# A change to a kernel

A Trainium2 kernel in raw Bass. Each change is traced through the code before it is run; then its result is given, and at the end why.

## The inputs

From the reference program:

~~~python
D_MODEL = 1024
BATCH = 1
SEQ = 1024
DEPTH = 1
D_MIX = D_MODEL
D_RWKV = D_MIX // 2
D_CONV = D_MIX - D_RWKV
HEAD_DIM = 64
N_RWKV_HEADS = D_RWKV // HEAD_DIM
N_CONV_GROUPS = D_CONV // HEAD_DIM
W_LORA = 32
A_LORA = 32
V_LORA = 32
G_LORA = 96
CONV_WIDTH = 31
FFN_CONV_WIDTH = 3
D_FF = 2816
GLU_COLS = 2 * D_CONV
RWKV_COLS = 3 * D_RWKV + W_LORA + A_LORA + G_LORA
COLS_FIRST = GLU_COLS + RWKV_COLS
COLS_REST = COLS_FIRST + V_LORA
RMS_EPS = 1e-6
LN_EPS = 1e-5
GN_EPS = 64e-5
CHUNK = 64
N_META = 16
PAD = CHUNK - N_META
A_KDIM = 128
A_HEADS = D_MODEL // A_KDIM
A_FDIM = A_HEADS * A_KDIM
A_WIDTH = D_MODEL // 2
A_VDIM = A_WIDTH // A_HEADS
POOL_WINDOWS = (2, 4, 8, 16)
B_GROUPS = 4
B_WIDTH = D_MODEL // 2
B_GDIM = B_WIDTH // B_GROUPS
N_BRANCH = 2
SPLITS = (A_FDIM, 2 * A_FDIM, 2 * A_FDIM + A_WIDTH, 2 * A_FDIM + 2 * A_WIDTH,
          2 * A_FDIM + 2 * A_WIDTH + B_WIDTH, 2 * A_FDIM + 2 * A_WIDTH + B_WIDTH + D_MODEL)
CONV_W = 3
EPS = 1e-6
def setup_inputs(seed=0):
    out = dict(first_inputs(seed))
    for name, value in second_inputs(seed + 1).items():
        if name != "x":
            out[name + "_2"] = value
    return out
def setup_inputs(seed=0):
    import zlib
    import numpy as np
    out = dict(_drawn_inputs(seed))
    spreads = {}
    factors = {'decay_up': 3.453,
     'lnx_b': 8.0,
     'cconv_b': 4.359,
     'cln_b': 8.0,
     'ffn_conv_b': 6.46,
     'meta_tokens_2': 4.113,
     'lb_logits_2': 3.359,
     'norm1_g_2': 2.817,
     'b_f_2': 8.0,
     'head_norm_g_2': 5.998,
     'conv_b_2': 64.0,
     'pool_scale_2': 2.812,
     'norm2_g_2': 8.0}
    for name, (base, spread) in spreads.items():
        noise = np.random.default_rng([zlib.crc32(name.encode()), seed]).standard_normal(out[name].shape)
        drawn = base * np.exp(spread * noise) if base else spread * noise
        out[name] = __import__('jax').numpy.asarray(drawn.astype(out[name].dtype))
    for name, factor in factors.items():
        out[name] = (out[name] * factor).astype(out[name].dtype)
    return out
~~~

## The kernel

This version passes the check below. Parts that the changes do not touch are left out, as marked.

~~~python
import itertools
from collections import namedtuple
from contextlib import ExitStack
import concourse.bass as bass
from concourse import mybir
import numpy as np
ALU = mybir.AluOpType
ACT = mybir.ActivationFunctionType
AX = mybir.AxisListType
F32 = mybir.dt.float32
F32R = mybir.dt.float32r
P = 128
T = 1024
D = 1024
KD = D // P
NT = T // P
# ... lines 17 to 24 left out
H = 8
# ... lines 26 to 50 left out
PIECES, FIRST, ROWS = param_rows()
# ... lines 52 to 80 left out
        self.sem, self.names, self.before, self.turn, self.next = sem, list(names), list(names), len(names), 0
    def order(self, names):
        self.before, self.names = self.names, list(names)
    def fill(self, eng, j, names):
        assert self.next == len(names)
        self.skip(eng, j, self.turn - len(names))
    def start(self, eng):
        eng.sem_inc(self.sem, self.turn)
    def skip(self, eng, j, n):
        eng.wait_ge(self.sem, (j + 1) * self.turn + self.next)
        eng.sem_inc(self.sem, n)
        self.next = (self.next + n) % self.turn
    def by(self, instruction, name):
        assert self.names[self.next] == name, (self.names[self.next], name)
        self.next = (self.next + 1) % self.turn
        instruction.then_inc(self.sem, 1)
    def wait(self, eng, j, name, back=0):
        names = self.before if back else self.names
        eng.wait_ge(self.sem, (j + 1 - back) * self.turn + names.index(name) + 1)
# ... lines 100 to 113 left out
class Scope:
    used = []
    def __init__(self, nc, tag, side="left", at=None):
        self.nc, self.tag, self.side, self.at, self.ctx = nc, tag, side, at, ExitStack()
# ... lines 118 to 121 left out
    def sb(self, name, shape, dt=F32):
        if self.at is None:
            return self.ctx.enter_context(self.nc.sbuf_tensor(f"{self.tag}_{name}", shape, dt, side=self.side))
# ... lines 125 to 127 left out
    def ps(self, name, shape, dt=F32):
        return self.ctx.enter_context(self.nc.psum_tensor(f"{self.tag}_{name}", shape, dt))
# ... lines 130 to 299 left out
        self.raw = s.sb("w_raw", [P, KD, P])
# ... lines 301 to 303 left out
        self.landed = [s.sem(f"w_landed{e}") for e in range(2)]
# ... lines 305 to 311 left out
    def load(self, sp, n, slot, src, first=False):
# ... lines 313 to 317 left out
    def split_hi(self, nc, act, n, turn, slot, m=P, first=False):
        act.wait_ge(self.landed[slot], 16 * (turn + 1))
        if not first:
            act.wait_ge(self.product_ready, n - 1)
        nc.scalar.activation(self.hi[:, slot, :, 0:m], self.raw_of(n, m), ACT.Copy).then_inc(
            self.hi_ready, 1)
    def split_lo(self, eng, tensor_tensor, n, slot, m=P):
        eng.wait_ge(self.hi_ready, n + 1)
        tensor_tensor(self.lo[:, slot, :, 0:m], self.raw_of(n, m),
                                self.hi[:, slot, :, 0:m], ALU.subtract).then_inc(self.lo_ready, 1)
# ... lines 328 to 335 left out
def first_projections(nc, ins, table, col_mu, col_landed, hi, lo, c, rkv, low, conv, projected, quarter0):
# ... lines 337 to 342 left out
    with Scope(nc, "proj1", at=WEIGHTS1) as s:
# ... lines 344 to 393 left out
        def scalar(act):
# ... lines 395 to 407 left out
            def seed(f):
                act.wait_ge(st.psum_free, 2 * f + 2)
                column, bias = FIRST["cconv_w"] + f, FIRST["cconv_b"] + f
                nc.scalar.activation(conv[:, f, :], c[:, f, 0:T], ACT.Identity, scale=table[:, column:column + 1],
                                     bias=table[:, bias:bias + 1]).then_inc(projected.seeded, 1)
# ... lines 413 to 428 left out
        def vector(dve):
            def split_lo(n):
                st.split_lo(dve, nc.vector.tensor_tensor, n, n % 2, rows(n))
            def shift(n):
                kind, j, m = order[n - GLU]
                dst = rkv[:, j, :] if kind == "rkv" else low[0:m, j, :]
                column = j if kind == "rkv" else 12 + j
# ... lines 436 to 444 left out
            taps = first_taps(nc, dve, table, c, conv, projected)
# ... lines 446 to 468 left out
def first_taps(nc, dve, table, c, conv, projected):
    todo = iter([(f, t) for f in range(4) for t in range(min(f, 1), CONVW)])
    def taps(n):
        for f, t in itertools.islice(todo, n):
            column = FIRST["cconv_w"] + 4 * t + f
            if t == 0:
                bias = FIRST["cconv_b"] + f
# ... lines 476 to 484 left out
RAWS = 3
EARLY = 4
# ... lines 487 to 521 left out
def early_wout_buffers(nc, w, hi, lo, rkv, conv):
    def at(offset, name, dt=F32R):
        return Scope(nc, "wout1", at=offset).sb(name, [P, D], dt)
    raw = [at(offset, f"raw{e}", F32) for e, offset in enumerate(WOUT1_SLOTS[2 * EARLY:])]
# ... lines 526 to 530 left out
def recurrence1(nc, ins, consts, table, ident, rkv, low, c, conv, projected, wout):
    place = quarter_pieces()
    CONSTS_LANDED = 16 * 8
    with Scope(nc, "rec1") as s:
# ... lines 535 to 553 left out
        slots = [WEIGHTS1 + n * KD * P * 4 for n in range(7)]
        lba, xt, lm1, xx, lm0, kk, tt = (at(slots[n]).sb(name, shape) for n, (name, shape) in enumerate((
# ... lines 556 to 731 left out
        def scalar_pieces(act):
# ... lines 733 to 760 left out
            def key_scale(q):
# ... lines 762 to 766 left out
                for pair in range(PAIRS):
                    last = activation(kf[:, pair_cols(pair)], a[:, pair_cols(pair)], ACT.Identity, scale=col("k_a", pair),
                                      bias=keep[:, pair:pair + 1])
# ... lines 770 to 816 left out
            def gains(q):
                for h in range(2):
                    await_taken(act, f"yx{h}", q)
                    for pair in (2 * h, 2 * h + 1):
                        last = activation(sqd[:, pair_cols(pair)], sqd[:, pair_cols(pair)], ACT.Identity,
                                          scale=col("lnx_g", pair), bias=col("lnx_b", pair))
# ... lines 823 to 1568 left out
def project_and_norm(nc, tag, w, hi, lo, x, ident, gain, x_src, following, post_gain=None, x_dst=None,
# ... lines 1570 to 1575 left out
    with Scope(nc, tag, at=WOUT1_REST if early else STAGE) as s:
        if mixed:
# ... lines 1578 to 1580 left out
            raw = [raws.sb(f"raw{e}", [P, D]) for e in range(RAWS)]
            normed = Scope(nc, tag, at=WOUT2_NORMED).sb("normed", [P, 2, D])
            s.at = WOUT2_REST
        else:
            w_hi, w_lo = ([t[order.index(k)][:] for k in range(KD)] for t in (early.w_hi, early.w_lo))
            raw = early.raw
# ... lines 1587 to 1636 left out
        def sync(sp):
            if mixed:
                sp.wait_ge(mixed.o_lo_ready, KD // 2)
            for n in range(done + RAWS if early else 0, KD):
                if n >= RAWS:
                    sp.wait_ge(w_lo_ready, n - RAWS + 1 - done)
                sp.dma_start(raw[n % RAWS][:], w[order[n] * P:(order[n] + 1) * P, :]).then_inc(raw_landed[n % RAWS], 16)
# ... lines 1644 to 1671 left out
        def gpsimd(pool):
            for n in range(done, KD):
# ... lines 1674 to 1679 left out
                nc.gpsimd.tensor_tensor(w_lo[k], raw[n % RAWS][:], w_hi[k], ALU.subtract).then_inc(w_lo_ready, 1)
# ... lines 1681 to 1750 left out
        def scalar(act):
            def statistics(i, src, scratch, col, sums_sem, std_sem):
# ... lines 1753 to 1756 left out
                nc.scalar.activation(std[0:m, col:col + 1], sums[0:m, col:col + 1], ACT.Sqrt, scale=1.0 / D,
                                     bias=eps[0:m, :]).then_inc(std_sem, 1)
# ... lines 1759 to 1789 left out
        def vector(dve):
# ... lines 1791 to 1796 left out
            def split(i):
                dve.wait_ge(hi_ready, i + 1)
                vec.tensor_tensor(lo[:, :, columns(i)], turned_of(i)[:, :, 0:rows(i)], hi[:, :, columns(i)].bitcast(F32),
                                  ALU.subtract).then_inc(lo_ready, 1)
# ... lines 1801 to 1803 left out
            if early:
                for n, k in enumerate(order[done:]):
                    dve.wait_ge(src_hi_ready, n + 1)
                    vec.tensor_tensor(lo[:, k, :], early.sources[k], hi[:, k, :].bitcast(F32), ALU.subtract).then_inc(
# ... lines 1808 to 1851 left out
def feed_forward(nc, tag, ins, table, ident, hi, lo, f, second, post_gain, out_dst, x_src=None, gain=None, meta_src=None,
# ... lines 1853 to 1855 left out
    taps, bias = (FIRST["conv_w_2"], FIRST["conv_b_2"]) if second else (FIRST["ffn_conv_w"], FIRST["ffn_conv_b"])
    wide = F1 // P if second else 2 * F1 // P
    groups = F1 // P
    c0 = META if second else 0
    ctx = 2 if second else 0
    func = ACT.Silu if second else ACT.Gelu_apprx_tanh
    half = KD // 2
    DOWN = [f"down{t}" for t in range(2 * NT)]
# ... lines 1864 to 1876 stand in the diff
        low = Scope(nc, tag, at=LOW)
        r03 = slot.sb("r03", [P, 2, half, P])
# ... lines 1879 to 1882 left out
        S1 = low.sb("S1", [P, half, P])[:]
# ... lines 1884 to 1888 left out
        hid_hi, hid_lo = (s.sb(n, [P, 2, T], F32R) for n in ("hid_hi", "hid_lo"))
        y = s.sb("y", [P, 3 * SPAN] if second else [P, 2, T])
        ug, uu = s.sb("ug", [P, ctx + T]), s.sb("uu", [P, T])
# ... lines 1892 to 1894 left out
        R11, R12, R21, R22 = r03[:, 0], r03[:, 1], r12[:, 0], r12[:, 1]
        slots = [(w03[0][:, 0], w03[1][:, 0]), (w12[0][:, 0], w12[1][:, 0]), (w12[0][:, 1], w12[1][:, 1]),
                 (w03[0][:, 1], w03[1][:, 1])]
        y0 = y[:, 0:T] if second else y[:, 0, :]
        staged = uu[:] if second else y[:, 1, :]
# ... lines 1900 to 1905 left out
        d_raw, xbuf = room[:, 0:2, last_half], room[:, 2, last_half]
# ... lines 1907 to 1910 left out
        bank_b, bank_c = out[1][:, 0, :], out[0][:, 2 if second else 1, :]
# ... lines 1912 to 1931 left out
        late_turned = [] if second else [acc[:, b:b + 2, :].rearrange("p a b -> p (a b)").rearrange("p (k m) -> p k m", k=KD)
                                         for b in (2, 0)]
# ... lines 1934 to 1939 stand in the diff
        hid20 = [T2_[:, e].rearrange("p k m -> p (k m)").rearrange("p (a b) -> p a b", a=2) for e in range(2)]
        last_w = [t[:, e].rearrange("p k m -> p (k m)").rearrange("p (a b) -> p a b", a=2)
# ... lines 1942 to 1945 left out
        spare = ug[:, 0:D]
        normed = y
        landed = {n: s.sem(f"landed{n}") for n in ("11", "12", "21", "22")}
# ... lines 1949 to 1952 left out
        A = Made(s.sem("scalar_made"), act_names)
        V = Made(s.sem("vector_made"), dve_names)
        M = Made(s.sem("tensor_made"), pe_names)
        G = Made(s.sem("pool_made"), pool_names)
# ... lines 1957 to 1965 left out
        if second:
            drained, stored = s.sem("drained"), s.sem("stored")
        else:
            drained, stored, x_ready, lo_ready = join.drained, join.stored, join.x_ready, join.lo_ready
# ... lines 1970 to 1975 left out
        def orders(act_order, pool_order, pe_order, dve_order):
            for made, names in ((A, act_order), (G, pool_order), (M, pe_order), (V, dve_order)):
                made.order(names)
        def turns(eng, turn):
            orders(act_first, pool_first, pe_names, dve_names)
            orders(act_names, pool_names, pe_names, dve_names)
            turn(1, 1, True, first=True)
            orders(act_names, pool_names, pe_names, dve_names)
            turn(2, 0, True)
            with eng.Fori(0, (ALONE - 2) // 2) as h:
# ... lines 1986 to 1991 stand in the diff
        def new_columns(n):
            return slice(META + (n - 1) * P, META + n * P) if n else slice(0, META)
        def new_rows(n):
            return P if n else META
        def load_block(sp, g, name):
            c, k0, dst = {"11": (0, 0, R11), "12": (0, 512, R12), "21": (F1, 0, R21), "22": (F1, 512, R22)}[name]
            sp.dma_start(dst, up[k0:k0 + 512, bass.ds(g * P + c, P)].rearrange("(k p) m -> p k m", p=P)).then_inc(
                landed[name], 16)
# ... lines 2000 to 2009 left out
        def sync(sp):
            def turn(g, par, has_down, first=False, last=False):
# ... lines 2012 to 2015 left out
                if has_down:
                    G.wait(sp, j, "dlo")
                    sp.sem_inc(cleared, 1)
                    load_down(sp, g)
                if not last:
# ... lines 2021 to 2034 stand in the diff
            load_block(sp, 1, "11")
            load_block(sp, 1, "12")
# ... lines 2037 to 2039 left out
            orders(act_first, pool_first, pe_names, dve_names)
            G.wait(sp, 0, "S4")
# ... lines 2042 to 2051 stand in the diff
            sp.wait_ge(last_lo_ready, 2)
            load_last(sp, LAST)
            M.wait(sp, j, "P4")
# ... lines 2055 to 2073 left out
        def plain_split_lo(pool, n):
# ... lines 2075 to 2078 left out
            w, raw = plain_operands(n)
            nc.gpsimd.tensor_tensor(w[1][:], raw[:], w[0][:], ALU.subtract).then_inc(plain_lo, 1)
# ... lines 2081 to 2100 left out
        def t_split_lo(eng, tensor_tensor, t, name, sem):
            eng.wait_ge(t_hi_ready, HI_ORDER.index((t, name)) + 1)
            tensor_tensor(t_part(t, name, 1), t_raw_of(t, name), t_part(t, name, 0).bitcast(F32), ALU.subtract).then_inc(
# ... lines 2104 to 2137 left out
        def gpsimd(pool):
            tt = nc.gpsimd.tensor_tensor
            def split_lo(j, name, slot_, raw, back=0):
                A.wait(pool, j, f"hi_{name}")
                G.by(tt(slots[slot_][1], raw, slots[slot_][0], ALU.subtract), f"lo_{name}")
            def next_group(g, j):
                split_lo(j, "P2", 3, R12)
                pool.wait_ge(landed["21"], (g + 2) * 16)
                pool.wait_ge(landed["22"], (g + 2) * 16)
                G.by(tt(S1, R21, R22, ALU.add), "S1")
                pool.wait_ge(landed["11"], (g + 2) * 16)
                G.wait(pool, j, "S1")
                G.by(tt(R21, R11, R21, ALU.subtract), "S3")
                split_lo(j, "P1", 0, R11)
                G.wait(pool, j, "lo_P1")
# ... lines 2153 to 2170 stand in the diff
            plain_split_lo(pool, 1)
            for t, name in POOL_LO[4:7]:
                t_split_lo(pool, tt, t, name, t_pool_lo)
            pool.wait_ge(t_pool_lo, 7)
            orders(act_first, pool_first, pe_names, dve_names)
            G.start(pool)
            G.skip(pool, 0, 4)
            split_lo(0, "P1", 0, R11)
            for block in ("21", "22", "11"):
                pool.wait_ge(landed[block], 2 * 16)
            G.by(tt(S1, R21, R22, ALU.add), "S1")
            G.wait(pool, 0, "S1")
# ... lines 2183 to 2188 left out
            G.wait(pool, 0, "lo_P2")
            G.by(tt(R12, R12, R11, ALU.subtract), "S4")
            turns(pool, turn)
            for n in range(4):
                pool.wait_ge(last_hi_ready, n + 1)
                if n % 2:
                    tt(last_w[n][:, 1, :], r12_flat, last_w[n][:, 0, :], ALU.subtract).then_inc(last_lo_ready, 1)
                else:
                    tt(last_w[n][:, 1, :].rearrange("p (a b) -> p a b", a=2), d_raw,
                       last_w[n][:, 0, :].rearrange("p (a b) -> p a b", a=2), ALU.subtract).then_inc(last_lo_ready, 1)
# ... lines 2199 to 2228 left out
        def tensor(pe):
# ... lines 2230 to 2245 left out
            def down_tile(par, t):
                i, h = t // 2, t % 2
                for part, (a, b) in enumerate(((hid_hi, d_hi), (hid_lo, d_hi), (hid_hi, d_lo))):
                    mm = nc.tensor.matmul(accs[t % len(accs)], a[:, par, i * P:(i + 1) * P], b[:, h, :],
                                          start=part == 0, stop=part == 2)
                return mm
            def turn(g, par, has_down, first=False, last=False):
# ... lines 2253 to 2259 stand in the diff
                        if first:
                            pe.wait_ge(plain_hid_lo, 1)
                        else:
                            V.wait(pe, j, "hid_lo")
                    for t in range(4 * chunk, 4 * chunk + 4):
                        if t >= len(accs):
                            V.wait(pe, j, f"down{t - len(accs)}")
                        elif t == 0:
                            V.wait(pe, j, DOWN[-1], back=1)
                        M.by(down_tile(1 - par, t), f"down{t}")
                G.wait(pe, j, "lo_P1", back=1)
                A.wait(pe, j, "c11", back=1)
# ... lines 2272 to 2274 left out
                G.wait(pe, j, "lo_P6", back=1)
                V.wait(pe, j, "c21", back=1)
# ... lines 2277 to 2280 left out
                G.wait(pe, j, "lo_P5", back=1)
                V.wait(pe, j, "c12", back=1)
                if first:
                    wait_block(pe, "T1")
                M.by(block_product(2, block_t(T1), [bank_c], True), "P5")
                G.wait(pe, j, "lo_P2", back=1)
                A.wait(pe, j, "x")
                M.by(gate_product(3, half, False), "P2")
                downs(0)
                G.wait(pe, j, "lo_P7")
                V.wait(pe, j, "u2")
                if first:
# ... lines 2293 to 2322 stand in the diff
                if n >= 2:
                    pe.wait_ge(lo_ready, n - 1)
# ... lines 2325 to 2329 left out
            M.start(pe)
# ... lines 2331 to 2335 left out
            orders(act_first, pool_first, pe_names, dve_names)
            M.skip(pe, 0, len(pe_names))
            turns(pe, turn)
            j = turn_of(LAST)
            for k in range(4):
                pe.wait_ge(last_lo_ready, k + 1)
                if k == 3:
# ... lines 2343 to 2350 stand in the diff
            if second:
                V.wait(pe, j, "c21")
# ... lines 2353 to 2360 stand in the diff
                last_product(i)
                turn_tile(i - 1)
            pe.wait_ge(drained, NT - 1)
# ... lines 2364 to 2370 left out
        def plain_split_hi(act, n):
            for name in (("21", "22") if n % 2 else ("11", "12")):
                act.wait_ge(landed[name], 16 * (n // 2 + 1))
            if n:
                act.wait_ge(t_pool_lo, 2)
            w, raw = plain_operands(n)
            nc.scalar.activation(w[0][:], raw[:], ACT.Copy).then_inc(plain_hi, 1)
        def first_hi(act):
            plain_split_hi(act, 0)
        def scalar(act):
            activation = nc.scalar.activation
            def column(g, at, e):
                return table[:, bass.ds(g + (at + e * (F1 // P)), 1)]
            def statistics(n, src, scratch, col, sums_sem, std_sem):
# ... lines 2385 to 2387 left out
                activation(std[0:m, col:col + 1], sums[0:m, col:col + 1], ACT.Sqrt, scale=1.0 / D,
                           bias=eps[0:m, :]).then_inc(std_sem, 1)
            def post_statistics(i):
                act.wait_ge(drained, i + 1)
# ... lines 2392 to 2395 left out
            def split_tile(n):
                act.wait_ge(turned_ready, n + 1)
                activation(new_hi[:, :, new_columns(n)], turned[(n + 1) % 2][:, :, 0:new_rows(n)], ACT.Copy).then_inc(
                    hi_ready, 1)
            def plain_conv(n):
# ... lines 2401 to 2410 left out
                activation(dst, src, ACT.Identity, scale=column(g, taps + 2 * wide, e), bias=column(g, bias, e)).then_inc(
# ... lines 2412 to 2416 left out
            def plain_hidden_hi(g):
# ... lines 2418 to 2422 left out
                activation(hid_hi[:, g % 2, :], staged, ACT.Copy).then_inc(plain_hid_hi, 1)
            def last_split(n):
                if n % 2:
                    act.wait_ge(last_landed, 16 * (n // 2 + 1))
                    src = r12_flat
                else:
                    act.wait_ge(d_landed, 16 * (LAST - 2 + n // 2))
                    src = d_raw
                dst = last_w[n][:, 0, :]
                activation(dst if n % 2 else dst.rearrange("p (a b) -> p a b", a=2), src, ACT.Copy).then_inc(
                    last_hi_ready, 1)
            def turn(g, par, has_down, first=False, last=False):
                j = turn_of(g)
                def split_hi(name, slot_, raw):
                    A.by(activation(slots[slot_][0], raw, ACT.Copy), f"hi_{name}")
                if has_down:
# ... lines 2439 to 2446 stand in the diff
                M.wait(act, j, "P1")
                G.wait(act, j, "S3", back=1)
                split_hi("P7", 0, R21)
                if first:
                    A.skip(act, j, 1)
                else:
                    V.wait(act, j, "hid")
                    M.wait(act, j, "P6")
                    dst = hid20[0][:, 0, :] if last else hid_hi[:, 1 - par, :]
                    A.by(activation(dst, staged, ACT.Copy), "hid_hi")
                M.wait(act, j, "P6")
                G.wait(act, j, "S4", back=1)
                split_hi("P3", 1, R12)
                M.wait(act, j, "P5")
                act.wait_ge(landed["22"], (g + 1) * 16)
                split_hi("P4", 2, R22)
                if last:
                    last_split(0)
                M.wait(act, j, "P2")
                V.wait(act, j, "tapgb", back=1)
                if first:
                    act.wait_ge(t_dve_lo, len(DVE_LO))
                if second:
                    activation(ug[:, 0:2], flat[0][:, 0:2], ACT.Copy)
# ... lines 2471 to 2508 stand in the diff
                t_split_hi(act, t, name)
            act.wait_ge(t_pool_lo, 6)
# ... lines 2511 to 2514 left out
            orders(act_first, pool_first, pe_names, dve_names)
            A.start(act)
            A.skip(act, 0, 7)
            for name, slot_, raw, block in (("P1", 0, R11, "11"), ("P2", 3, R12, "12")):
                act.wait_ge(landed[block], 2 * 16)
# ... lines 2520 to 2526 left out
            G.wait(act, 0, "S2")
# ... lines 2528 to 2530 left out
            A.skip(act, 0, 2 if second else 3)
# ... lines 2532 to 2536 left out
            j = turn_of(LAST)
            if not second:
# ... lines 2539 to 2547 stand in the diff
                return
            split_tile(0)
            following.first_hi(act)
# ... lines 2551 to 2560 left out
            for i in range(4, NT):
                post_statistics(i)
                split_tile(i - 1)
                tile_statistics(i)
            split_tile(NT - 1)
            split_tile(NT)
        def vector(dve):
            vec = nc.vector
            def column(g, at, e):
# ... lines 2570 to 2576 stand in the diff
                vec.reciprocal(inv[0:m, col:col + 1], std[0:m, col:col + 1]).then_inc(inv_sem, 1)
                dve.wait_ge(inv_sem, n + 1)
            def scale(i):
# ... lines 2580 to 2594 left out
            def split_tile(n):
                dve.wait_ge(hi_ready, n + 1)
                cols = new_columns(n)
                vec.tensor_tensor(new_lo[:, :, cols], turned[(n + 1) % 2][:, :, 0:new_rows(n)], new_hi[:, :, cols].bitcast(F32),
                                  ALU.subtract).then_inc(lo_ready, 1)
# ... lines 2600 to 2616 left out
            def plain_hidden(g):
                dve.wait_ge(plain_g, g + 1)
                if second:
# ... lines 2620 to 2624 left out
                    vec.tensor_tensor(staged[:, at:T], flat[1][:, at:T], y[:, 2 * SPAN:3 * SPAN], ALU.mult).then_inc(
# ... lines 2626 to 2628 left out
                else:
                    dve.wait_ge(plain_tap, 2 * g + 2)
                    vec.tensor_tensor(staged, staged, y[:, 0, :], ALU.mult).then_inc(plain_hid, 1)
            def plain_hidden_lo(g):
                dve.wait_ge(plain_hid_hi, g + 1)
                vec.tensor_tensor(hid_lo[:, g % 2, :], staged, hid_hi[:, g % 2, :].bitcast(F32), ALU.subtract).then_inc(
                    plain_hid_lo, 1)
            def add_down(t):
                dst = f[:, t // 2, (t % 2) * 512:(t % 2) * 512 + 512]
# ... lines 2638 to 2646 stand in the diff
                        V.by(add_down(t), f"down{t}")
                def tap(dst, src, e, back, name):
                    at = taps + (2 - back) * wide
                    if second:
                        V.by(vec.scalar_tensor_tensor(dst, src[:, 2 - back:2 - back + T], column(g, at, e), dst, ALU.mult,
                                                      ALU.add), name)
                    else:
                        V.by(vec.scalar_tensor_tensor(dst[:, back:T], src[:, 0:T - back], column(g, at, e), dst[:, back:T],
# ... lines 2655 to 2657 left out
                else:
                    A.wait(dve, j, "gelu", back=1)
                    V.wait(dve, j, "c21" if second else "tapub", back=1)
                    V.by(vec.tensor_tensor(staged, staged, y0, ALU.mult), "hid")
                M.wait(dve, j, "P6")
                A.wait(dve, j, "x")
                late = ug[:, ctx + 512:ctx + T]
                if first:
                    dve.wait_ge(t_dve_lo, len(DVE_LO))
                V.by(vec.tensor_tensor(late, bank_b, xbuf, ALU.add), "u2")
                if first:
                    V.skip(dve, j, 1)
                else:
                    A.wait(dve, j, "hid_hi")
# ... lines 2672 to 2690 stand in the diff
                downs(9, 10)
# ... lines 2692 to 2699 stand in the diff
                    tap(staged, uu, 1, 1, "tapua")
                downs(14)
                if not second:
# ... lines 2703 to 2708 stand in the diff
            V.skip(dve, 0, len(dve_names))
            for t, name in DVE_LO[0:4]:
                t_split_lo(dve, vec.tensor_tensor, t, name, t_dve_lo)
# ... lines 2712 to 2727 left out
            A.wait(dve, j, "gelu")
            V.wait(dve, j, "c21" if second else "tapub")
            vec.tensor_tensor(staged, staged, y0, ALU.mult).then_inc(last_hid, 1)
# ... lines 2731 to 2734 left out
            vec.tensor_tensor(hid20[1][:, 1, :], staged, hid20[1][:, 0, :].bitcast(F32), ALU.subtract).then_inc(
# ... lines 2736 to 2742 left out
            split_tile(0)
            last_drain(0)
            last_drain(1)
            scale(0)
            residual(0)
            scale(1)
            residual(1)
            normalise(1)
# ... lines 2751 to 2761 stand in the diff
            split_tile(NT)
    beginning = FirstUp(first_load, second_load, first_hi, first_lo, first_dense, second_dense, early_hi, early_lo,
                        token_sums, summed, t_step, late_turned)
# ... lines 2765 to 2770 left out
UNITS = 4
UNIT = 2 * P
# ... lines 2773 to 2811 left out
def mixer2(nc, ins, consts, table, ident, hi, lo, proj, oa, ob, join, branch):
    w = ins["w_in_2"][0]
    place = mixer_pieces()
    slots = H * UNITS
# ... lines 2816 to 2818 left out
    with Scope(nc, "mix2", at=STAGE) as s:
        slot = Scope(nc, "mix2", at=SLOT)
        raw = slot.sb("raw", [P, KD, P])
        kt = s.sb("kt", [P, 2, 2, P])
        S = s.sb("S", [P, 2, N])
# ... lines 2824 to 2840 left out
        wide = UNIT + TAIL2
# ... lines 2842 to 2911 left out
        def load_raw(sp, n):
            blk = BLOCKS2[n]
            sp.dma_start(raw[:], w[:, blk * P:(blk + 1) * P].rearrange("(k p) m -> p k m", p=P)).then_inc(raw_landed, 16)
# ... lines 2915 to 2934 left out
        def gpsimd(pool):
            tt = nc.gpsimd.tensor_tensor
            def weight_lo(n):
                pool.wait_ge(hi_ready, n + 1)
                tt(w_lo[n % 2][:], raw[:], w_hi[n % 2][:], ALU.subtract).then_inc(lo_ready, 1)
            def distances(u, l):
# ... lines 2941 to 2953 left out
                tt(d4[:, :, 1, :], a4[:, :, 1, :], ref, ALU.subtract).then_inc(d_ready, 1)
# ... lines 2955 to 2989 left out
        def scalar(act):
# ... lines 2991 to 3032 left out
            def activate_head(h):
                await_block_taken(act, FS + h)
                await_block_taken(act, QS + h)
                activation(sf[:, h % 2, :], sf[:, h % 2, :], ACT.Sigmoid,
                           bias=table[:, FIRST["b_f_2"] + h:FIRST["b_f_2"] + h + 1])
# ... lines 3038 to 3381 left out
        def tensor(pe):
# ... lines 3383 to 3468 left out
            def sums_of(j):
# ... lines 3470 to 3532 left out
def branch_buffers(nc):
    def at(offset, name, shape, dt=F32):
        return Scope(nc, "branch", at=offset).sb(name, shape, dt)
    raw = [at(a, f"raw{e}", [P, KD, P]) for e, a in enumerate((108544, 182528))]
# ... lines 3537 to 3542 left out
def branches(nc, ins, buffers, proj, oa_full, mix_hi, mix_lo, s):
    w = [ins["w_branch_a_2"][0], ins["w_branch_b_2"][0]]
    raw, w_hi, w_lo, gates, oa, ob = buffers
# ... lines 3546 to 3615 left out
        vec = nc.vector
# ... lines 3617 to 3647 left out
        second = [blk2.sb(n, [P, KD, T2P], F32R)[:, :, 0:T2] for n in ("hi", "lo")]
# ... lines 3649 to 3720 left out
~~~

## The check

Each version is built for the chip and then run in the instruction-level simulator with its race detector on. The run must end, and the outputs must be finite and agree with the reference within bounds. A version can fail by a data race, a semaphore race, a deadlock, NaN or inf, wrong values, a read of memory that it has not written, or a refusal by the build. The simulator fills memory that was never written with NaN and refuses most reads of bytes that still belong to an earlier tile. The race detector takes semaphore waits and drains, with what follows from them, as order. Queue order serves between TensorE's matmuls and transposes, except in the row-tile case below; on another engine it does not order a compute instruction's write after an earlier compute instruction's read, whatever the distance. It also counts as data races, when nothing orders them, two engines on one PSUM bank and 32-partition quadrant, reads included; two matmuls from different row tiles of one tiling mode into one bank and quadrant; and two Pool instructions in which different Q7 cores both read or both write the same 16 partitions, the cores being counted from each operand's start partition. A wait on an engine's compute instruction covers its earlier compute instructions. Most reads of SBUF or PSUM bytes last written under another tensor's name are refused, padding included.

## Change 1, to the kernel above

~~~diff
--- before.py
+++ after.py
@@ -1864,13 +1864,21 @@
     CHUNKS = [DOWN[0:4], DOWN[4:8], DOWN[8:12], DOWN[12:16]]
     act_names = ["dhi", "x", "hi_P7", "hid_hi", "hi_P3", "hi_P4", "c11", "hi_P2", "hi_P1", "hi_P6", "convg", "gelu", "hi_P5"]
     pool_names = ["dlo", "lo_P7", "lo_P3", "lo_P4", "lo_P2", "S1", "S3", "lo_P1", "S2", "S4", "lo_P6", "lo_P5"]
-    dve_names = ["hid", "u2", "hid_lo"] + CHUNKS[0] + ["u3", "c22"] + CHUNKS[1] + ["c12", "down8", "tapga", "down9",
+    dve_names = ["hid", "u2", "hid_lo", "s5"] + CHUNKS[0] + ["c22"] + CHUNKS[1] + ["c12", "down8", "tapga", "down9",
                  "down10", "tapgb", "down11", "c21", "down12", "down13"]
     if second:
         dve_names += ["down14", "down15"]
     else:
         act_names += ["convu"]
         dve_names += ["tapua", "down14", "tapub", "down15"]
+    dve_alone = ["hid", "u2", "hid_lo", "lo_P3", "lo_P4", "s5", "c22", "c12", "c21", "tapga", "tapgb"]
+    act_alone = ["x", "hi_P7", "hid_hi", "hi_P3", "hi_P4", "c11", "hi_P2", "hi_P1", "convg", "hi_P6", "hi_P5"]
+    pool_alone = ["lo_P7", "S1", "S3", "lo_P1", "S2", "lo_P6", "lo_P5", "lo_P2", "S4"]
+    pe_alone = ["P1", "P6", "P5", "P2", "P7", "P3", "P4"]
+    if not second:
+        dve_alone += ["tapua", "tapub"]
+        act_alone += ["convu"]
+    act_alone += ["gelu"]
     pe_names = ["P1", "P6", "P5", "P2"] + CHUNKS[0] + ["P7"] + CHUNKS[1] + ["P3"] + CHUNKS[2] + ["P4"] + CHUNKS[3]
     with Scope(nc, tag, at=STAGE if second else STAGE1) as s:
         slot = Scope(nc, tag, at=SLOT)
@@ -1934,6 +1942,7 @@
         y3 = y[:, 0:3 * SPAN].rearrange("p (a b) -> p a b", a=3) if second else None
         a_main = flat[0][:, 2:1022].rearrange("p (a b) -> p a b", a=2)[:, :, 0:256] if second else bank_a
         sums_at = [acc[:, 0:2, :], out[0][:, 0:2, :], out[1][:, 0:2, :]] if second else [acc[:, 0:2, :], acc[:, 2:4, :]]
+        sums_of = [sums_at[i % 3] if second else out[0][:, 0:2, :] if i == 2 else sums_at[i % 2] for i in range(NT)]
         turned = [o[:, 0:2, :].rearrange("p a b -> p (a b)").rearrange("p (f m) -> p f m", f=KD) for o in out]
         tail = Scope(nc, tag, at=t_at + 4 * D)
         post_gains, xs = tail.sb("post_gains", [P, D])[:], tail.sb("xs", [P, 2, D])
@@ -1986,6 +1995,7 @@
                 turn(2 * h + 3, 1, True)
                 turn(2 * h + 4, 0, True)
             for g in range(ALONE + 1, groups):
+                orders(act_alone, pool_alone, pe_alone, dve_alone)
                 turn(g, g % 2, False, last=g == LAST)
         def turn_of(g):
             return g
@@ -2021,14 +2031,14 @@
                     G.wait(sp, j, "lo_P7")
                     sp.sem_inc(cleared, 1)
                     load_block(sp, g + 1, "21")
-                    G.wait(sp, j, "lo_P3")
+                    (G if has_down else V).wait(sp, j, "lo_P3")
                     sp.sem_inc(cleared, 1)
                     load_block(sp, g + 1, "12")
-                    G.wait(sp, j, "lo_P4")
+                    (G if has_down else V).wait(sp, j, "lo_P4")
                     sp.sem_inc(cleared, 1)
                     load_block(sp, g + 1, "22")
                     if not (isinstance(g, int) and g + 2 > LAST):
-                        G.wait(sp, j, "lo_P6")
+                        G.wait(sp, j, "lo_P6" if has_down else "S4")
                         sp.sem_inc(cleared, 1)
                         load_block(sp, g + 2, "11")
             sp.wait_ge(plain_lo, 1)
@@ -2042,10 +2052,10 @@
             load_block(sp, 2, "11")
             turns(sp, turn)
             j = turn_of(LAST)
-            G.wait(sp, j, "lo_P3")
+            V.wait(sp, j, "lo_P3")
             if following is not None:
                 following.first_load(sp)
-            G.wait(sp, j, "lo_P4")
+            V.wait(sp, j, "lo_P4")
             load_last(sp, LAST - 2)
             sp.wait_ge(last_lo_ready, 1)
             load_down(sp, LAST - 1)
@@ -2153,18 +2163,34 @@
                 G.by(tt(R11, S1, R11, ALU.subtract), "S2")
                 G.wait(pool, j, "S2")
                 G.by(tt(R12, R12, R11, ALU.subtract), "S4")
+            def next_group_alone(g, j):
+                pool.wait_ge(landed["21"], (g + 2) * 16)
+                pool.wait_ge(landed["22"], (g + 2) * 16)
+                G.by(tt(S1, R21, R22, ALU.add), "S1")
+                pool.wait_ge(landed["11"], (g + 2) * 16)
+                G.wait(pool, j, "S1")
+                G.by(tt(R21, R11, R21, ALU.subtract), "S3")
+                split_lo(j, "P1", 0, R11)
+                G.wait(pool, j, "lo_P1")
+                G.by(tt(R11, S1, R11, ALU.subtract), "S2")
+                split_lo(j, "P6", 1, R11)
+                split_lo(j, "P5", 2, S1)
+                split_lo(j, "P2", 3, R12)
+                G.wait(pool, j, "lo_P2")
+                G.by(tt(R12, R12, R11, ALU.subtract), "S4")
             def turn(g, par, has_down, first=False, last=False):
                 j = turn_of(g)
                 if has_down:
                     A.wait(pool, j, "dhi")
                     G.by(tt(d_lo, d_raw, d_hi, ALU.subtract), "dlo")
-                else:
-                    G.skip(pool, j, 1)
                 split_lo(j, "P7", 0, R21)
+                if not has_down:
+                    if not last:
+                        next_group_alone(g, j)
+                        G.fill(pool, j, pool_alone)
+                    return
                 split_lo(j, "P3", 1, R12)
                 split_lo(j, "P4", 2, R22)
-                if last:
-                    return
                 next_group(g, j)
                 split_lo(j, "P6", 1, R11)
                 split_lo(j, "P5", 2, S1)
@@ -2253,7 +2279,6 @@
                 j = turn_of(g)
                 def downs(chunk):
                     if not has_down:
-                        M.skip(pe, j, 4)
                         return
                     if chunk == 0:
                         G.wait(pe, j, "dlo")
@@ -2293,30 +2318,34 @@
                     wait_block(pe, "T3")
                 M.by(block_product(0, block_t(T3), [bank_b], False), "P7")
                 downs(1)
-                G.wait(pe, j, "lo_P3")
-                V.wait(pe, j, "c22")
+                if has_down:
+                    G.wait(pe, j, "lo_P3")
+                V.wait(pe, j, "s5")
                 M.by(block_product(1, b22, [bank_c], False), "P3")
                 downs(2)
-                G.wait(pe, j, "lo_P4")
-                V.wait(pe, j, "u3")
+                if has_down:
+                    G.wait(pe, j, "lo_P4")
+                V.wait(pe, j, "c22")
                 if first:
                     wait_block(pe, "T4")
                 M.by(block_product(2, block_t(T4), [bank_b], False), "P4")
                 downs(3)
+                if not has_down and not last:
+                    M.fill(pe, j, pe_alone)
             def last_down(i, ks):
                 for h in range(2):
                     for k in ks:
                         a_hi, a_lo = (hid_hi[:, k], hid_lo[:, k]) if k < 2 else (hid20[k - 2][:, 0], hid20[k - 2][:, 1])
                         w = last_w[k]
                         for part, (a, b) in enumerate(((a_hi, w[:, 0]), (a_lo, w[:, 0]), (a_hi, w[:, 1]))):
-                            mm = nc.tensor.matmul(sums_at[i % len(sums_at)][:, h, :], a[:, i * P:(i + 1) * P],
+                            mm = nc.tensor.matmul(sums_of[i][:, h, :], a[:, i * P:(i + 1) * P],
                                                   b[:, 512 * h:512 * h + 512], start=k == 0 and part == 0,
                                                   stop=k == 3 and part == 2)
                 if ks[-1] == 3:
                     mm.then_inc(product_ready, 1)
             def last_product(i):
-                if i >= len(sums_at):
-                    pe.wait_ge(drained, i + 1 - len(sums_at))
+                if i >= 3:
+                    pe.wait_ge(drained, i - 2 if second else i - 1)
                 last_down(i, range(4))
             def turn_tile(n):
                 pe.wait_ge(normed_ready, n + 1)
@@ -2343,8 +2372,8 @@
                     if not second:
                         turn_tile(0)
                     pe.wait_ge(last_hid_lo, 1)
-                for i in range(2):
-                    if k == 0 and second and i:
+                for i in range(2 if second else 3):
+                    if k == 0 and i == (1 if second else 2):
                         A.wait(pe, j, "c11")
                         V.wait(pe, j, "c12")
                     last_down(i, [k])
@@ -2353,8 +2382,8 @@
                 for i in range(2, NT):
                     last_product(i)
                 return
-            last_product(2)
             last_product(3)
+            pe.wait_ge(drained, 3)
             turn_tile(1)
             turn_tile(2)
             for i in range(4, NT):
@@ -2439,8 +2468,6 @@
                     act.wait_ge(d_landed, g * 16)
                     M.wait(act, j, DOWN[-1], back=1)
                     A.by(activation(d_hi, d_raw, ACT.Copy), "dhi")
-                else:
-                    A.skip(act, j, 1)
                 M.wait(act, j, "P1")
                 V.wait(act, j, "c21", back=1)
                 A.by(activation(xbuf.rearrange("p (a b) -> p a b", a=2) if second else xbuf, a_main, ACT.Copy), "x")
@@ -2471,38 +2498,51 @@
                     A.by(activation(ug[:, 2:514].rearrange("p (a b) -> p a b", a=2), a_main, ACT.Copy), "c11")
                 else:
                     A.by(activation(ug[:, 0:512], a_main, ACT.Copy), "c11")
+                def convolve_gate():
+                    V.wait(act, j, "c12")
+                    V.wait(act, j, "hid")
+                    A.wait(act, j, "c11")
+                    A.by(activation(y0, ug[:, ctx:ctx + T], ACT.Identity, scale=column(g, taps + 2 * wide, 0),
+                                    bias=column(g, bias, 0)), "convg")
+                def activate():
+                    V.wait(act, j, "tapgb")
+                    A.by(activation(y0, y0, func), "gelu")
+                def convolve_up():
+                    if not second:
+                        V.wait(act, j, "c21")
+                        V.wait(act, j, "hid_lo")
+                        A.by(activation(staged, uu[:], ACT.Identity, scale=column(g, taps + 2 * wide, 1),
+                                        bias=column(g, bias, 1)), "convu")
                 if last:
-                    A.skip(act, j, 3)
                     last_split(1)
-                else:
-                    act.wait_ge(landed["12"], (g + 2) * 16)
-                    split_hi("P2", 3, R12)
-                    act.wait_ge(landed["11"], (g + 2) * 16)
-                    M.wait(act, j, "P7")
-                    split_hi("P1", 0, R11)
-                    G.wait(act, j, "S2")
-                    M.wait(act, j, "P3")
-                    split_hi("P6", 1, R11)
-                V.wait(act, j, "c12")
-                V.wait(act, j, "hid")
-                A.wait(act, j, "c11")
-                A.by(activation(y0, ug[:, ctx:ctx + T], ACT.Identity, scale=column(g, taps + 2 * wide, 0),
-                                bias=column(g, bias, 0)), "convg")
-                V.wait(act, j, "tapgb")
-                A.by(activation(y0, y0, func), "gelu")
-                if last:
-                    A.skip(act, j, 1)
+                    A.skip(act, j, 2)
+                    convolve_gate()
+                    A.skip(act, j, 2)
                     M.wait(act, j, "P7")
                     last_split(2)
-                else:
-                    G.wait(act, j, "S1")
-                    M.wait(act, j, "P4")
-                    split_hi("P5", 2, S1)
-                if not second:
-                    V.wait(act, j, "c21")
-                    V.wait(act, j, "hid_lo")
-                    A.by(activation(staged, uu[:], ACT.Identity, scale=column(g, taps + 2 * wide, 1),
-                                    bias=column(g, bias, 1)), "convu")
+                    convolve_up()
+                    activate()
+                    return
+                act.wait_ge(landed["12"], (g + 2) * 16)
+                split_hi("P2", 3, R12)
+                act.wait_ge(landed["11"], (g + 2) * 16)
+                M.wait(act, j, "P7")
+                split_hi("P1", 0, R11)
+                if not has_down:
+                    convolve_gate()
+                G.wait(act, j, "S2")
+                M.wait(act, j, "P3")
+                split_hi("P6", 1, R11)
+                if has_down:
+                    convolve_gate()
+                    activate()
+                G.wait(act, j, "S1")
+                M.wait(act, j, "P4")
+                split_hi("P5", 2, S1)
+                convolve_up()
+                if not has_down:
+                    activate()
+                    A.fill(act, j, act_alone)
             for t, name in HI_ORDER[4:6]:
                 t_split_hi(act, t, name)
             for t, name in HI_ORDER[6:8]:
@@ -2539,9 +2579,9 @@
                 act.wait_ge(meta_landed, 16)
                 V.wait(act, j, "tapgb")
                 statistics(0, meta, ug[0:META, 0:D], 0, sums_ready, std_ready)
+            last_split(3)
             act.wait_ge(last_hid, 1)
             activation(hid20[1][:, 0, :], staged, ACT.Copy).then_inc(last_hid_hi, 1)
-            last_split(3)
             if second:
                 for i in range(NT):
                     post_statistics(i)
@@ -2570,7 +2610,7 @@
                 return table[:, bass.ds(g + (at + e * (F1 // P)), 1)]
             def last_drain(i):
                 dve.wait_ge(product_ready, i + 1)
-                vec.tensor_tensor(f[:, i, :], sums_at[i % len(sums_at)].rearrange("p a b -> p (a b)"), f[:, i, :],
+                vec.tensor_tensor(f[:, i, :], sums_of[i].rearrange("p a b -> p (a b)"), f[:, i, :],
                                   ALU.add).then_inc(drained, 1)
             def inverse(n, m, col, std_sem, inv_sem):
                 dve.wait_ge(std_sem, n + 1)
@@ -2638,9 +2678,14 @@
                 return vec.tensor_tensor(dst, accs[t % len(accs)], dst, ALU.add)
             def turn(g, par, has_down, first=False, last=False):
                 j = turn_of(g)
+                def alone_lo(name, slot_, raw):
+                    A.wait(dve, j, f"hi_{name}")
+                    V.by(vec.tensor_tensor(slots[slot_][1], raw, slots[slot_][0].bitcast(F32), ALU.subtract), f"lo_{name}")
+                def sum_21():
+                    M.wait(dve, j, "P4")
+                    V.by(vec.tensor_tensor(uu[:, 0:512], bank_b, xbuf, ALU.add), "c21")
                 def downs(*ts):
                     if not has_down:
-                        V.skip(dve, j, len(ts))
                         return
                     for t in ts:
                         M.wait(dve, j, f"down{t}")
@@ -2672,19 +2717,25 @@
                     hh, hl = ((hid20[0][:, 0, :], hid20[0][:, 1, :]) if last else
                               (hid_hi[:, 1 - par, :], hid_lo[:, 1 - par, :]))
                     V.by(vec.tensor_tensor(hl, staged, hh.bitcast(F32), ALU.subtract), "hid_lo")
-                downs(0, 1, 2, 3)
-                M.wait(dve, j, "P7")
+                if not has_down:
+                    alone_lo("P3", 1, R12)
+                    alone_lo("P4", 2, R22)
+                M.wait(dve, j, "P5")
                 if second and first:
                     dve.wait_ge(plain_hid_lo, 1)
                     dve.wait_ge(plain_hid_hi, 1)
                 elif second:
                     V.wait(dve, j, "hid_lo")
-                V.by(vec.tensor_tensor(uu[:, 512:T], bank_b, xbuf, ALU.add), "u3")
-                V.wait(dve, j, "u3")
-                V.by(vec.tensor_tensor(uu[:, 512:T], bank_c, uu[:, 512:T], ALU.add), "c22")
+                V.by(vec.tensor_tensor(uu[:, 512:T], bank_c, xbuf, ALU.add), "s5")
+                downs(0, 1, 2, 3)
+                M.wait(dve, j, "P7")
+                V.wait(dve, j, "s5")
+                V.by(vec.tensor_tensor(uu[:, 512:T], bank_b, uu[:, 512:T], ALU.add), "c22")
                 downs(4, 5, 6, 7)
                 M.wait(dve, j, "P3")
                 V.by(vec.tensor_tensor(late, bank_c, late, ALU.add), "c12")
+                if not has_down:
+                    sum_21()
                 downs(8)
                 A.wait(dve, j, "convg")
                 tap(y0, ug, 0, 1, "tapga")
@@ -2692,8 +2743,8 @@
                 V.wait(dve, j, "tapga")
                 tap(y0, ug, 0, 2, "tapgb")
                 downs(11)
-                M.wait(dve, j, "P4")
-                V.by(vec.tensor_tensor(uu[:, 0:512], bank_b, xbuf, ALU.add), "c21")
+                if has_down:
+                    sum_21()
                 downs(12, 13)
                 if not second:
                     A.wait(dve, j, "convu")
@@ -2703,6 +2754,8 @@
                     V.wait(dve, j, "tapua")
                     tap(staged, uu, 1, 2, "tapub")
                 downs(15)
+                if not has_down and not last:
+                    V.fill(dve, j, dve_alone)
             vec.memset(eps[:], RMS_EPS).then_inc(eps_ready, 1)
             V.start(dve)
             orders(act_first, pool_first, pe_names, dve_names)
@@ -2751,11 +2804,13 @@
             for i in range(2, NT):
                 last_drain(i)
                 normalise(i)
+                if i == NT - 1:
+                    split_tile(i - 1)
                 scale(i)
                 if i == 3:
                     split_tile(1)
                 residual(i)
-                if i >= 3:
+                if 3 <= i < NT - 1:
                     split_tile(i - 1)
             normalise(NT)
             split_tile(NT - 1)
~~~

### Trace

1. Hunks in order.
   - Name lists: `u3` is replaced by `s5`; new `dve_alone`, `act_alone`, `pool_alone`, `pe_alone`.
   - `sums_of` gives tile 2 of the first feed-forward `out[0][:, 0:2, :]`.
   - `turns` calls `orders` with the alone lists for g > ALONE.
   - SP waits on `lo_P3`/`lo_P4` move from G to V in alone turns; the R11 reload waits for `S4`; the two SP waits after `turns` also move to V.
   - Pool: `next_group_alone`; `lo_P3`/`lo_P4` leave Pool in alone turns.
   - PE: the `M.skip` of downs becomes `M.fill`; P3 waits `s5`, P4 waits `c22`; tail matmuls use `sums_of`.
   - ACT: `dhi` skip dropped; convg/convu/gelu reordered; `last_split(3)` moved up.
   - DVE: `alone_lo`, early `s5`, early `c21`, fill; `split_tile(6)` moved earlier.

2. Do the counts fill a turn? `turn` is fixed at construction. ACT: 13 names (14 first), alone 12 (13), so fill adds 1. Pool: 12 against 9, fill 3. PE: 23 against 7, fill 16. DVE: 25 (27) against 11 (13), fill 14. `skip` waits for `(j + 1) * self.turn + self.next` before incrementing, so the filler cannot overtake a completion, and `next` returns to 0.

3. Does `by` meet its asserted names? Pool emits lo_P7, S1, S3, lo_P1, S2, lo_P6, lo_P5, lo_P2, S4: equal to `pool_alone`. ACT emits x, hi_P7, hid_hi, hi_P3, hi_P4, c11, hi_P2, hi_P1, convg, hi_P6, hi_P5, (convu), gelu: equal. The last ACT turn skips 2 after c11 and 2 after convg, which match. DVE emits hid, u2, hid_lo, lo_P3, lo_P4, s5, c22, c12, c21, tapga, tapgb, (tapua, tapub): equal. `back=1` at g = ALONE+1 uses `before`, still the full lists; at later g both are alone lists. These agree.

4. Does `s5` break a PSUM or uu hazard? P5 writes bank_c, and `M.wait(dve, j, "P5")` precedes the read. P3 writes bank_c after `V.wait(pe, j, "s5")`. P7's bank_b is read by `c22`, and P4 waits `c22`. The uu half was last read by earlier taps; `hid` waits the previous `tapub`, or `hid_lo` is waited when uu is staged. The order is held.

5. Is there a cycle in an alone turn? DVE `lo_P4` needs hi_P4, which needs P5; P7 needs lo_P7 and u2; P3 needs s5; P4 needs c22; c21 needs P4; convg needs c12 and hid; hi_P6 needs S2, whose lo_P1 needs hi_P1, issued before convg; convu needs c21; gelu needs tapgb, which precedes tapua on DVE. No edge returns.

6. Weight slots with the new DVE writer: `lo_P3` writes slot 1's low half after hi_P3, which waits P6, the previous reader. hi_P6 waits P3, and P3's `s5` wait covers `lo_P3` by count. Slot 2 is alike through P5 and P4. Pool S4 overwrites R12 after lo_P2. R11 is reloaded after S4, which follows lo_P6. In a non-last alone turn SP also waits `lo_P7` before loading "21", so R21 is safe there.

7. What about the last turn, where `if not last:` drops those SP loads and waits? After `turns`, SP issues only `V.wait(sp, j, "lo_P3")`, `V.wait(sp, j, "lo_P4")`, then `load_last(sp, LAST - 2)`. Which bytes does it write? `last_split(1)` waits `last_landed` and reads `r12_flat` into a `last_w` half used as 1024 columns (`512 * h` with h to 1). R12 has only half * P = 512 columns, while `r12`, `[:, 0]` of which is R21 and `[:, 1]` R22, has 2 * 512 = 1024. So `r12_flat` covers R21 and R22. Its defining line is left out, but width and name leave this reading.

8. Who still reads R21 in that turn? `split_lo(j, "P7", 0, R21)` on Pool: it waits `hi_P7` and reads R21. Formerly SP waited G's `lo_P4`, a later Pool count, which covered `lo_P7`. Now the wait is on V. Does V's `lo_P4` imply Pool's `lo_P7`? DVE before it waited gelu of the previous turn, P6, x, hid_hi, hi_P3, hi_P4. hi_P3 rests on P6 and the previous S4; hi_P4 on P5 and a landing. PE issues P1, P6, P5, P2 before its `G.wait(pe, j, "lo_P7")`, so P5 and P6 carry nothing about it. `s5` and P7 come after `lo_P4`. No path leads from `lo_P7` at LAST to this DMA.

9. Could SP hold an older wait that covers it? Its last G waits are in turn LAST-1: lo_P7 of that turn, and earlier S4. They are one turn short. The body of `load_last` is left out; the printed call sites put their guards outside it (`sp.wait_ge(last_lo_ready, 2)` before the second). The DMA write into R21 and the Pool read are thus unordered. The Trainium skill's overview says engines run in parallel and only semaphores order them.

10. Remaining places. Tile 2 in `out[0]`: at k = 0 the loop waits c11 and c12 before i = 2. `turn_tile(1)` reuses out[0] after `pe.wait_ge(drained, 3)`. `last_product(3)` waits drained 2, which frees sums_at[1]; i = 4 waits 3. In the second, i = 3 waits drained 1. `last_split(3)` before `last_hid` needs last_lo_ready 2, which Pool reaches from last_hi_ready 2, independent of `last_hid`. `split_tile(6)` waits hi_ready 7, fed after drained 8, already issued. The operands of `alone_lo` are SBUF F32 with a bitcast half, legal on DVE.

11. Forecast: counts, banks and ordering cycles hold, while the moved SP wait loses its cover of Pool's `lo_P7` read of R21 before the last weights are loaded over it. The lack of order exists on every schedule, so a detector that judges by semaphore order should report a data race. The remaining doubt is the unseen body of `load_last`.

Verdict before the run: it fails with a data race (chance of passing: 14 in 100).

### Result

The version failed with a data race.

~~~text
RaceCondition: Single-core race (core 0)
WRITE(ffn1_r12_7134) without proper synchronization with prior op READ(ffn1_r12_7134) which is Pool instruction #329, but this WRITE is only synchronized with Pool instructions through #328. The current op is SDMA packets on HWDGE queue of SP (qSPDynamicHW) engines 0,1,2,3,4,5,6,7,8,9,10,11,12,13,14,15 (#196 on engine 0).
Prior Instruction I-7819 :  PL TensorTensor wait:S[ffn1_scalar_made]>=310 out=[dt.float32r@ffn1_w03l_7131_set:[[1024, 128], [1, 512]]] in=[dt.float32@ffn1_r12_7134_set:[[1024, 128], [1, 512]], dt.float32r@ffn1_w03h_7130_set:[[1024, 128], [1, 512]]] op=AluOpType.subtract  update:S[ffn1_pool_made]++1
Current Instruction I-7392 :  SP DMACopy wait:S[ffn1_vector_made]>=599 out=[dt.float32@ffn1_r12_7134_set:[[1024, 128], [1, 1024]]] in=[dt.float32@ffn_down_set+2490368:[[1024, 128], [1, 1024]]] queue=qSPDynamicHW mode=Copy oob_is_err=True cce_op=AluOpType.bypass single_packet=False ant_dge_precooked=True  update:S[ffn1_last_landed]+=16
~~~

## Trying a fix

Step 8 found this race. SP's `vector_made` wait of 599 is 22 * 27 + 5, `lo_P4` at LAST; Pool #329's wait of 310 is 22 * 14 + 2, `hi_P7`. `load_last(sp, LAST - 2)` needs Pool's `lo_P7`; waiting before `first_load` restores that cover for both loads.

~~~diff
--- before.py
+++ after.py
@@ -2054,4 +2054,5 @@
             j = turn_of(LAST)
             V.wait(sp, j, "lo_P3")
+            G.wait(sp, j, "lo_P7")
             if following is not None:
                 following.first_load(sp)
~~~

SP waits for `pool_made` 22 * 12 + 1 = 265, which Pool's `lo_P7` at LAST supplies, so its read of R21 ends before the DMA. The wait adds no cycle: `lo_P7` needs `hi_P7`, P1 and the previous `S3`, none of which needs either load. No count or space changes. The risk is a second race hidden by the first, in the left-out placement of `last_w` or in the reordered tail. Chance of passing: 77 in 100.

The patched version passed the check.

The run confirms that the wait on `lo_P7` closes the reported race; the patched version was not run on a chip. It cures the fault and keeps the change whole. Placed before `first_load`, it also holds that load back, which is more order than the message asks for. The failing run reported nothing on `first_load`, whose body is left out, so its need of this cover is not shown. The printed code shows no other place to mend.

## Why change 1 failed

The deciding rule is the check's: a DMA's write needs semaphore order after another engine's earlier compute read of the same bytes. `G.wait(sp, j, "lo_P4")` gave it before the change, as a Pool count later than `lo_P7`. A chip could be harmed: the Trainium skill's architecture page says engines run in parallel, ordered only by semaphores, so the DMA could replace R21 while Pool still reads it (not run).

The trace in hindsight. The trace's forecast was right, and by the real cause; steps 7 and 8 decided it.

Step 9 has one false count. It says of `lo_P7` and `S4`: "They are one turn short." The `lo_P7` wait belongs to turn LAST-1. The `S4` wait is skipped there, since g + 2 exceeds LAST, so SP's last one is from LAST-2, two turns short. The finding is unaffected. Step 7's "SP issues only" leaves out `following.first_load(sp)`, which the code places between the two V waits when `following` is given.

Step 7 inferred from width and name that `r12_flat` spans R21 and R22. The message's 1024-column write to the `r12` buffer confirms the overwrite. It also settles step 11's doubt: the body of `load_last` holds no wait that covers the read.

To carry over. When work moves from one engine to another and a wait follows it, list every earlier instruction of the old engine that the wait also covered, and find another path for each whose order is still needed, above all in the last turn where other waits drop out.
